# A change to a kernel

A Trainium2 kernel in Tile. Each change is traced through the code before it is run; then its result is given, and at the end why.

## The inputs

From the reference program:

~~~python
D_MODEL = 1024
BATCH = 1
SEQ = 256
DEPTH = 2
CHUNK = 64
Q_BLOCK = 128
HEAD_DIM = 64
ATTN_HEADS = D_MODEL // 128
CONV_GROUPS = D_MODEL // 256
HGRN_HEADS = D_MODEL // 256
CONV_WIDTH = 3
ATTN_W = ATTN_HEADS * HEAD_DIM
CONV_C = CONV_GROUPS * HEAD_DIM
HGRN_W = HGRN_HEADS * HEAD_DIM
D_MIX = ATTN_W + CONV_C + HGRN_W
IN_SIZES = (ATTN_W, ATTN_W, ATTN_W, ATTN_HEADS,
            CONV_C, CONV_C, CONV_C,
            HGRN_W, HGRN_W, HGRN_W, HGRN_W)
D_IN = sum(IN_SIZES)
IN_SPLITS = [int(v) for v in np.cumsum(IN_SIZES)[:-1]]
D_FF = (7 * D_MODEL) // 2
N_EXPERTS = 8
TOP_K = 2
N_DENSE = (DEPTH + 1) // 2
N_MOE = DEPTH // 2
EPS = 1e-6
FORGET_BIAS_MEAN = 3.0
MASK_VALUE = -1e30
MASK_LOG_DECAY = -1e4
TINY = 1e-30
GRID_W = 64
A_HEADS = 8
A_KV_HEADS = 2
A_GROUP = A_HEADS // A_KV_HEADS
A_HEAD_DIM = 64
AXIAL_THETA = 10000.0
B_HEADS = 8
B_QK_DIM = 32
B_V_DIM = 2 * B_QK_DIM
B_ROT_DIM = B_QK_DIM // 4
ROPE_THETA = 500000.0
C_HEADS = 8
C_Q_RANK = 384
def setup_inputs(seed=0):
    out = dict(first_inputs(seed))
    for name, value in second_inputs(seed + 1).items():
        if name != "x":
            out[name + "_2"] = value
    return out
def setup_inputs(seed=0):
    import zlib
    import numpy as np
    out = dict(_drawn_inputs(seed))
    spreads = {}
    factors = {'hgrn_lb_logits': 6.948,
     'moe_router_b': 4.407,
     'ln1_g_2': 6.103,
     'a_q_norm_2': 8.0,
     'a_k_norm_2': 8.0,
     'b_lambda_2': 5.302,
     'b_subln_2': 8.0,
     'c_q_norm_2': 8.0,
     'c_kv_norm_2': 8.0,
     'ln2_g_2': 3.248,
     'final_g_2': 2.739}
    for name, (base, spread) in spreads.items():
        noise = np.random.default_rng([zlib.crc32(name.encode()), seed]).standard_normal(out[name].shape)
        drawn = base * np.exp(spread * noise) if base else spread * noise
        out[name] = __import__('jax').numpy.asarray(drawn.astype(out[name].dtype))
    for name, factor in factors.items():
        out[name] = (out[name] * factor).astype(out[name].dtype)
    return out
~~~

## The kernel

This version passes the check below. Parts that the changes do not touch are left out, as marked.

~~~python
import math
from contextlib import ExitStack, contextmanager, nullcontext
import numpy as np
import concourse.bacc as bacc
import concourse.bass as bass
import concourse.tile as tile
from concourse import mybir
from concourse.bass_utils import run_bass_kernel_spmd
F32 = mybir.dt.float32
F32R = mybir.dt.float32r
BF16 = mybir.dt.bfloat16
I32 = mybir.dt.int32
# ... lines 13 to 17 left out
DEPTH, SEQ, D, NT = 2, 256, 1024, 2
D_FF, D_FF_2, NE, CAP = 3584, 4096, 8, 128
EPS, TINY = 1e-6, 1e-30
P = 128
# ... lines 22 to 32 left out
def pack(w, chunks, nk, k_outer=False):
    units = []
    cols = [np.concatenate([w[:, a:b] for a, b in c], axis=1) if len(c) > 1 else w[:, c[0][0]:c[0][1]]
            for c in chunks]
    ng = w.shape[0] // (nk * P)
    order = ([(c, g) for g in range(ng) for c in range(len(cols))] if k_outer
             else [(c, g) for c in range(len(cols)) for g in range(ng)])
    for c, g in order:
        u = cols[c][g * nk * P:(g + 1) * nk * P].reshape(nk, P, -1).transpose(1, 0, 2)
# ... lines 42 to 52 left out
def constants():
# ... lines 54 to 60 left out
        same = (u // (2 * m)) == (t // (2 * m))
# ... lines 62 to 70 left out
    tri8 = np.tril(np.ones((NE, NE)), -1).reshape(1, NE * NE).astype(f)
    neg = np.where(t <= u, 0.0, -1e30).astype(f)
    s = np.arange(SEQ)
# ... lines 74 to 79 left out
def layout(a):
# ... lines 81 to 91 left out
    cols.append(a["moe_router_w"][0].reshape(8, P, NE).transpose(1, 0, 2).reshape(P, 64))
    d["p_col"] = np.ascontiguousarray(np.concatenate(cols, axis=1))
    row = lambda *v: np.concatenate([x.reshape(-1) for x in v])[None, :]
    d["p_row"] = row(*[a["attn_f_bias"][l] for l in range(DEPTH)], a["moe_router_b"][0],
                     *[v for l in range(DEPTH) for v in (a["a_q_norm_2"][l], a["a_k_norm_2"][l], a["b_lambda_2"][l])],
                     d.pop("c_tri8"))
    d["p_lb"] = row(a["hgrn_lb_logits"])
# ... lines 99 to 101 left out
    for l in range(DEPTH):
# ... lines 103 to 105 left out
        d[f"w1o{l}"] = pack(a["w_out"][l], even(D, 512), 4, True)
# ... lines 107 to 111 left out
        d[f"w2br{l}"] = np.concatenate([pack(a["w_branch_2"][l, n], [c], 4) for c in even(D, 512) for n in range(3)])
        d[f"w2o{l}"] = pack(a["w_out_2"][l], even(D, 512), 4, True)
        d[f"w2f{l}"] = pack(a["w_ff1_2"][l], even(D_FF_2, 512), 4)
        d[f"w2d{l}"] = pack(a["w_ff2_2"][l], even(D, 512), 4, True)
    d["wfg"] = pack(a["ffn_w_gate"][0], even(D_FF, 512), 4)
    d["wfu"] = pack(a["ffn_w_up"][0], even(D_FF, 512), 4)
    d["wfd"] = pack(a["ffn_w_down"][0], even(D, 512), 4, True)
    for k, n in (("wmg", "moe_w_gate"), ("wmu", "moe_w_up"), ("wmd", "moe_w_down")):
        for e in range(NE):
            w = a[n][0, e]
            d[f"{k}{e}"] = pack(w, even(w.shape[1], 512), 4, k == "wmd")
# ... lines 123 to 129 stand in the diff
        self.ctx, self.tc, self.nc, self.A = ctx, tc, tc.nc, dram
        pool = lambda name, **k: ctx.enter_context(tc.tile_pool(name=name, bufs=1, **k))
        self.cp, self.xp = pool("const"), pool("xpool")
        self.wp, self.sm = pool("weights"), pool("small")
        self.plan, self.parts_of, self.on_pool, self.hold, self.skip = [], {}, False, False, 0
        self.spare, self.slow, self.pending, self.ready, self.side, self.rate, self.credit = [], None, [], {}, None, 0.0, 0.0
        self.ps, self.rows = pool("psum", space=PSUM), pool("rows")
        self.started, self.gain, self.following = None, None, ()
        self.setup()
    lb, oml, first = (), (), []
    def setup(self):
        nc, cp, A = self.nc, self.cp, self.A
        self.x = []
        for t in range(NT):
            x = self.xp.tile([P, D], F32, name=f"x{t}")
            nc.sync.dma_start(x, A["x"][t * P:(t + 1) * P, :])
            self.x.append(x)
        self.col = cp.tile([P, A["p_col"].shape[1]], F32, name="col")
# ... lines 148 to 153 left out
        n = A["p_row"].shape[1]
        self.prow = cp.tile([P, n], F32, name="row")
# ... lines 156 to 173 left out
        self.tri8 = self.prow[:, n - NE * NE:].rearrange("p (a b) -> p a b", a=NE)
    @contextmanager
    def phase(self, name, pieces=1, extra=0, probs=4, share=0.0):
        with self.tc.tile_pool(name=name, bufs=1, reuse_waits="tile") as pool, self.tc.manual_schedule(engines={PE}):
            self.pieces, self.extra, self.extra_pool, self.loads, self.probs = pieces, extra, pool, 0, probs
            self.pool_share, self.spare = share, []
            yield pool
    def unit(self, src, nk, n):
        raw = self.load(src, nk * n)
        return self.unit_parts(raw, nk, n, self.on_pool)
    def load(self, src, n):
        i = self.loads % (RAW + self.extra + len(self.spare))
        self.loads += 1
        if self.slow:
            raw = self.slow[0]
        elif i < RAW:
            raw = self.wp.tile([P, 1024], F32, name="raw", bufs=RAW)
        elif i < RAW + self.extra:
            raw = self.extra_pool.tile([P, 1024], F32, name="rawx", bufs=self.extra)
        else:
            raw = self.spare[i - RAW - self.extra]
        self.nc.sync.dma_start(raw[:, :n], src)
        return raw
# ... lines 197 to 203 stand in the diff
        cut = 0 if on_pool else int(size * (1 - self.pool_share)) // P * P
        for i, j in ((0, cut), (cut, size)) if self.pieces == 2 else ((0, size),):
            nc.scalar.activation(hi[:, i:j], raw[:, i:j], AF.Copy)
        for engine, i, j in ((nc.vector, 0, cut), (nc.gpsimd, cut, size)):
            if i < j:
                engine.tensor_sub(lo[:, i:j], raw[:, i:j], hi[:, i:j].bitcast(F32))
        return tuple(v[:, :nk * n].rearrange("p (k n) -> p k n", k=nk) for v in (hi, lo))
    def whalf(self, name, i, h, nk=4, n=512):
        if (name, i, h) in self.parts_of:
            return self.parts_of.pop((name, i, h))
        k = -(-nk // 2)
        a, b = ((0, k), (k, nk))[h]
        if (name, i, h) in self.ready:
            return self.unit_parts(self.ready.pop((name, i, h)), b - a, n, self.on_pool)
        return self.unit(self.A[name][i * P:(i + 1) * P, a * n:b * n], b - a, n)
    def follow(self, plan):
        self.plan, self.hold = list(plan)[::-1], False
        for i in range(PARTS - 1):
            self.advance()
    def advance(self, on_pool=False):
        if self.skip:
            self.skip -= 1
        elif self.plan:
            key = self.plan.pop()
            self.on_pool = on_pool
# ... lines 229 to 249 stand in the diff
        nc = self.nc
        if gain is None:
            nc.scalar.activation(dh, src, AF.Copy)
            nc.vector.tensor_sub(dl, src, dh.bitcast(F32))
        else:
            nc.scalar.activation(dh, src, AF.Copy, scale=gain)
            nc.vector.scalar_tensor_tensor(dl, src, gain, dh.bitcast(F32), op0=OP.mult, op1=OP.subtract)
    def transpose_split(self, src, X, k0, ts, gain=None):
        nc = self.nc
        n = len(src)
        p = self.psum("tp", 2).rearrange("p (k n) -> p k n", k=4)
        for i, s in enumerate(src):
            nc.tensor.transpose(p[:, i, :], s, self.ident)
        if gain is None:
            self.split(p[:, :n, :], X[0][:, k0:k0 + n, ts], X[1][:, k0:k0 + n, ts])
        else:
            for i in range(n):
                self.split(p[:, i, :], X[0][:, k0 + i, ts], X[1][:, k0 + i, ts], gain[:, i:i + 1])
# ... lines 268 to 274 left out
    def row(self, t, shape=(P, D), dt=F32):
        return self.rows.tile(list(shape), dt, name=f"row{t}", bufs=1)
    def gain_row(self, i):
        g = self.rows.tile([P, D], F32, name="gain", bufs=1)
        self.nc.scalar.dma_start(g, self.A["p_gain"][i:i + 1, :].broadcast_to([P, D]))
        return g
    def row_rms(self, src, dst, gain):
# ... lines 282 to 284 left out
        halves = [slice(i * D // 2, (i + 1) * D // 2) for i in range(2)]
        for i, c in enumerate(halves):
            nc.scalar.activation(dst[:, c], src[:, c], AF.Square, scale=D ** -0.5, accum_out=ss[:, i:i + 1])
        nc.vector.tensor_scalar(ms[:, 0:1], ss[:, 0:1], ss[:, 1:2], EPS, op0=OP.add, op1=OP.add)
        nc.gpsimd.tensor_tensor(ms[:, 1:2], ms[:, 0:1], self.nhalf[:, 0:1], op=OP.pow)
        for c in halves:
            nc.vector.scalar_tensor_tensor(dst[:, c], src[:, c], ms[:, 1:2], gain[:, c], op0=OP.mult, op1=OP.mult)
# ... lines 292 to 302 left out
    def xT(self, name="xT"):
        return tuple(self.xp.tile([P, 8, SEQ], F32R, name=name + s, bufs=1) for s in "hl")
    def norm_tile(self, t, X, gain):
        r = self.row_rms(self.x[t], self.row(t), gain)
# ... lines 307 to 311 left out
    def fetch_gain(self):
        if self.following:
            self.gain = self.gain_row(self.following[0])
    def start_norm(self):
        if self.following and self.following[1]:
            X = self.xT()
            r, out = self.norm_tile(0, X, self.gain)
            self.later(out, KN["n0"])
            self.started = X, r
    def norm_T(self, i, after=3):
        if self.started:
            (X, r0), self.started = self.started, None
        else:
            if self.gain is None:
                self.gain = self.gain_row(i)
            X = self.xT()
            r0, out = self.norm_tile(0, X, self.gain)
            out()
        r1, out = self.norm_tile(1, X, self.gain)
        self.later(out, after)
        self.gain = None
        return X, [r0, r1]
    def tok(self, t):
        return slice(t * P, (t + 1) * P)
    def gemm(self, X, name, i, nk=4, n=512, groups=2, bank=("mm", 2)):
        W = [self.wunit(name, i * groups + g, nk, n) for g in range(groups)]
        for t in range(NT):
            p = self.psum(*bank)[:, :n]
            for g in range(groups):
                self.mm(p, X, g * nk, self.tok(t), W[g], g == 0, g == groups - 1)
            yield t, p
    def later(self, fn, after=1):
        if after == 0:
            return fn()
        self.pending.append([after, fn])
    def tick(self, all_of_them=False):
        ahead = not all_of_them and not self.hold
        if ahead and not KN["pb"]:
            self.advance()
        due = []
        for p in self.pending:
            p[0] -= 1
            if p[0] <= 0 or all_of_them:
                due.append(p)
        self.pending = [p for p in self.pending if p not in due]
        for p in due:
            p[1]()
        if ahead and KN["pb"]:
            self.advance()
        if not all_of_them:
            self.credit += self.rate
            while self.side and self.credit >= 1:
                self.credit -= 1
                self.step()
    def step(self):
        if next(self.side, self) is self:
            self.side = None
    def alongside(self, steps, rate, delay=0):
        self.side, self.rate, self.credit = steps, rate, -rate * delay
    def drain(self):
        while self.side:
            self.step()
    def add_out(self, acc, t, n):
        c = slice(n * 512, (n + 1) * 512)
        self.nc.vector.tensor_add(self.x[t][:, c], acc, self.x[t][:, c])
    def out_gemm(self, Y, name, parts=((0, 1), (2, 3)), last=True, before=None):
        if last:
            self.fetch_gain()
        for qs in parts:
            W = [[self.whalf(name, q // 2 * 2 + n, q % 2) for q in qs] for n in range(2)]
            for t in range(NT):
                if before and parts[-1] == qs:
                    before(t)
                for n in range(2):
                    p = self.psum(*(("acc", 4) if last and t else ("mm", 2)))
                    for i, q in enumerate(qs):
                        self.mm(p, Y, 2 * q, self.tok(t), [W[n][i]], i == 0, i == len(qs) - 1)
                    self.add_out(p, t, n)
                if t == 0 and parts[-1] == qs and last:
                    self.start_norm()
    def ffn(self, X, pool, chunks, up_fn, down):
        acc = [[self.psum("acc", 4) for _ in range(2)] for _ in range(NT)]
        def do_down(c, H):
            W = [self.wunit(down, c * 2 + n) for n in range(2)]
            for t in range(NT):
                for n in range(2):
                    self.mm(acc[t][n], H, 0, self.tok(t), W[n], c == 0, c == chunks - 1)
                    if c == chunks - 1:
                        self.add_out(acc[t][n], t, n)
                if t == 0 and c == chunks - 1:
# ... lines 402 to 404 left out
        for c in range(chunks):
            H = tuple(pool.tile([P, 4, SEQ], F32R, name="hT" + s, bufs=2) for s in "hl")
            for t, h in up_fn(c):
                self.later(lambda t=t, h=h, H=H: self.transpose_split(
                    [h[:, i * P:(i + 1) * P] for i in range(4)], H, 0, self.tok(t)), KN["h"])
            if prev is not None:
                do_down(c - 1, prev)
            prev = H
        self.tick(True)
        do_down(chunks - 1, prev)
    def dense_ffn(self, l):
        nc = self.nc
        with self.phase(f"ffn{l}", extra=5, share=KN["pf"]) as pool:
            X, _ = self.norm_T(2 * l + 1)
# ... lines 419 to 429 left out
    def relu_ffn(self, l):
        nc = self.nc
        with self.phase(f"ff2{l}", extra=5, share=KN["pf"]) as pool:
            X, _ = self.norm_T(5 + 2 * l)
# ... lines 434 to 484 left out
    def mixer1(self, l):
        nc, ps, sm = self.nc, self.ps, self.sm
        with self.phase(f"mix{l}", pieces=2, probs=3, share=KN["pm"]) as pool:
            tl = lambda name, shape, dt=F32, bufs=1, tag=None: pool.tile(shape, dt, name=name, tag=tag or name, bufs=bufs)
            X, _ = self.norm_T(2 * l, KN["nm"])
            lfh, lfl, rk, rq, rv, dc, av, sz, sn, sf = ({} for _ in range(10))
            name = f"w1b{l}"
            szg = self.rows.tile([P, NT, 512], F32, name="gain", bufs=1)
# ... lines 493 to 530 left out
            def decay_sums():
# ... lines 532 to 536 left out
                d = sm.tile([P, NT, 8], F32, name="dc")
                nc.vector.tensor_copy(d, p)
                for t in range(NT):
                    dc[t] = d[:, t, :]
            self.later(decay_sums, KN["dc"])
# ... lines 542 to 547 left out
            Y = self.xT("yT")
            kT, qT = tl("kT", [66, 8, SEQ]), tl("qT", [66, 8, SEQ])
            def finish(y, k0, scale=None):
                g = y.rearrange("p t g d -> p (t g) d")
                self.group_rms(g, 8, pool, g)
                if scale is not None:
# ... lines 554 to 556 left out
                for t in range(NT):
                    self.later(lambda t=t: self.transpose_split(
                        [self.flat(y[:, t], 2 * i, 2 * i + 2) for i in range(2)], Y, k0, self.tok(t),
                        self.g_out[l][:, k0:k0 + 2]), KN["fin"] + t)
# ... lines 561 to 563 left out
            for which, dst, gain in ((1, kT, self.g_k[l]), (2, qT, self.gq[l])):
                for t, p in self.gemm(X, name, which):
                    n = tl("qkn", [P, 8, 66], bufs=3, tag="tok")
                    self.group_rms(p.rearrange("p (h d) -> p h d", h=8), 8, pool, n[:, :, 0:64])
                    if which == 1:
                        nc.vector.memset(n[:, :, 64:65], 1.0)
                        nc.vector.tensor_scalar(n[:, :, 65:66], dc[t].unsqueeze(2), -1.0, None, op0=OP.mult)
                    else:
                        nc.vector.tensor_copy(n[:, :, 64:65], dc[t].unsqueeze(2))
                        nc.vector.memset(n[:, :, 65:66], 1.0)
                    self.later(lambda n=n, t=t, dst=dst, gain=gain: self.heads_T(
                        dst, [n[:, h, :] for h in range(8)], t, gain[:66], 66), KN["qk"])
                if which == 1:
                    self.alongside(hgrn(), KN["rH"], KN["dH"])
# ... lines 578 to 580 left out
            self.drain()
            self.alongside(self.fox(l, pool, qT, kT, av, Y), KN["rF"], KN["dF"])
# ... lines 583 to 601 left out
            self.drain()
            self.tick(True)
# ... lines 604 to 624 left out
    def softmax_rows(self, L, nh, S, pool, sums, name="prob", scale=1.0):
        nc, sm = self.nc, self.sm
        L = L[:, :nh * S].rearrange("p (h s) -> p h s", h=nh)
        nm = sm.tile([P, 4], F32, name="nm", bufs=3)[:, :nh]
        nc.vector.tensor_reduce(nm, L, axis=AX.X, op=OP.max, negate=True)
        if scale != 1.0:
            nc.vector.tensor_scalar(nm, nm, scale, None, op0=OP.mult)
        pr = pool.tile([P, 512], F32, name=name, bufs=self.probs)[:, :nh * S].rearrange("p (h s) -> p h s", h=nh)
        for i in range(nh):
            nc.scalar.activation(pr[:, i, :], L[:, i, :], AF.Exp, bias=nm[:, i:i + 1], scale=scale,
                                 accum_out=sums[:, i:i + 1])
        return pr
    def probs_T(self, blocks, pool, k):
# ... lines 638 to 640 left out
        for i, b in enumerate(blocks):
# ... lines 642 to 648 left out
    def fox(self, l, pool, qT, kT, av, Y):
# ... lines 650 to 652 left out
        for k in range(len(steps) + 2):
            if k > 1:
# ... lines 655 to 662 left out
                if h0 + 4 // (t + 1) == 8:
                    ya = self.over_sums(o[t], sums[t], pool)
                    self.group_rms(ya, 8, pool, ya)
                    self.later(lambda ya=ya, t=t: self.transpose_split(
                        [self.flat(ya, 2 * i, 2 * i + 2) for i in range(4)], Y, 0, self.tok(t), self.g_out[l][:, 0:4]),
                        KN["ya"])
# ... lines 669 to 688 left out
    def hgrn(self, l, pool, lfh, lfl, rk, rq, rv, y_r):
        nc = self.nc
        qk, R, At, Ax = {}, {}, {}, {}
        for c in range(2):
            cs = slice(c * P, (c + 1) * P)
# ... lines 694 to 697 left out
            qk[c] = pool.tile([P, 4, P], F32, name="qkT", bufs=2)
            nc.scalar.activation(qk[c], tp, AF.Copy)
            for t in range(NT):
                E = R[c, t] = pool.tile([P, 8, P], F32, name="tree", bufs=2) if c else self.row(t, (P, 8, P))
                for half in range(2):
                    dp = self.psum("acc", 4)
                    m = self.seg[:, t + 4 * half:t + 4 * half + 4, :]
                    nc.tensor.matmul(dp, lfh[t][:, cs], m, start=True, stop=False)
                    nc.tensor.matmul(dp, lfl[t][:, cs], m, start=False, stop=True)
                    nc.scalar.activation(E[:, 4 * half:4 * half + 4, :], dp.rearrange("p (k n) -> p k n", k=4),
                                         AF.Exp)
                x = 0 if t == 0 else 7
                nc.vector.tensor_mul(E[:, x, :], E[:, x, :], qk[c][:, 2 if t == 0 else 1, :])
                for j in range(7):
                    for up in range(2):
                        v = lambda a: a.rearrange("p (b u m) -> p b u m", u=2, m=1 << j)[:, :, up, :]
                        e = v(E[:, j + 1 - t, :])
                        nc.vector.tensor_mul(e, e, v(qk[c][:, t if up else 2 + t, :]))
                yield
        for c in range(2):
            At[c] = pool.tile([P, 4, P], F32, name="At", bufs=2)
            Ax[c] = pool.tile([P, 2, P], F32, name="Ax", bufs=2)
            for jj in range(-1, 7, 2):
                for h in range(2):
                    hs = slice(64 * h, 64 * h + 64)
                    lp = self.psum("acc", 4).rearrange("p (j t n) -> p j t n", j=2, t=2)
                    for j in (jj, jj + 1):
                        for t in range(NT):
                            a, b = ((qk[c][hs, 2 + t, :], qk[c][hs, t, :]) if j < 0
# ... lines 727 to 737 left out
            for h in range(2):
                hs = slice(64 * h, 64 * h + 64)
                xp = self.psum("tp", 2)[:, :P]
                nc.tensor.matmul(xp, R[c, 0][hs, 0, :], R[c, 1][hs, 7, :], start=True, stop=True)
                nc.scalar.activation(Ax[c][:, h, :], xp, AF.Copy)
            yield
        o = [self.psum("acc", 4)[:, :256].rearrange("p (h d) -> p h d", h=4) for _ in range(NT)]
        for i in range(4):
            c, h = divmod(i, 2)
            v = slice(i * 64, (i + 1) * 64)
# ... lines 748 to 753 left out
    def moe(self, l):
        nc, sm, A = self.nc, self.sm, self.A
        with self.phase("moe", extra=8, share=KN["pe"]) as pool:
            spare = self.ahead.tile([P, 4, D], F32, name="spare", tag="qT", bufs=1)
            self.spare = [spare[:, i, :] for i in range(4)]
# ... lines 759 to 761 left out
            X, h = self.norm_T(2 * l + 1, KN["n1"])
            H, gate, pos = {}, {}, {}
            most, most_i = (pool.tile([P, 1], t, name=n) for n, t in (("most", F32), ("mosti", I32)))
            lg, gates = (pool.tile([P, NT, NE], F32, name=n) for n in ("lg", "gates"))
            mask = pool.tile([P, NT, NE], BF16, name="mask")
            small = lambda name, shape: pool.tile(shape, F32, name=name, bufs=2)
            def route():
                w = pool.tile([P, 8, 2, NE], F32R, name="wrouter")
                self.split(self.w_router, w[:, :, 0, :], w[:, :, 1, :])
                for t in range(NT):
                    p = self.psum("tp", 2)
                    for k in range(8):
                        a, b = (v[:, k, self.tok(t)] for v in X)
                        nc.tensor.matmul(p[:, :2 * NE], a, w[:, k].rearrange("p a e -> p (a e)"), start=k == 0, stop=False)
                        nc.tensor.matmul(p[:, :NE], b, w[:, k, 0, :], start=False, stop=k == 7)
                    nc.vector.tensor_add(lg[:, t], p[:, :NE], self.prow[:, 16:24])
                    nc.vector.tensor_add(lg[:, t], lg[:, t], p[:, NE:2 * NE])
                    others = lg[:, t].unsqueeze(2).to_broadcast([P, NE, NE])
                    own = lg[:, t].unsqueeze(1).to_broadcast([P, NE, NE])
                    gt, eq = small("gt", [P, NE, NE]), small("eq", [P, NE, NE])
# ... lines 782 to 785 left out
                    rank = small("rank", [P, NE])
# ... lines 787 to 789 left out
                    if t == 1:
                        nm = small("rnm", [P, NT])
                        nc.vector.tensor_reduce(nm, lg, axis=AX.X, op=OP.max, negate=True)
                        for i in range(NT):
                            nc.scalar.activation(gates[:, i], lg[:, i], AF.Exp, bias=nm[:, i:i + 1])
                        self.advance(KN["u1"])
                    H[t] = tuple(pool.tile([P, D], F32R, name=f"h{t}{s}") for s in "hl")
# ... lines 797 to 801 left out
                for t in range(NT):
                    p = self.psum("tp", 2)[:, :NE]
# ... lines 804 to 806 left out
                    pos[t] = pool.tile([P, NE], F32, name=f"pos{t}")
# ... lines 808 to 810 left out
                self.advance(KN["u2"])
            def weigh():
                s = small("rsm", [P, NT])
                nc.vector.tensor_mul(gates, gates, mask)
                nc.vector.tensor_reduce(s, gates, axis=AX.X, op=OP.add)
                nc.vector.reciprocal(s, s)
                nc.vector.tensor_tensor(gates, gates, s.unsqueeze(2).to_broadcast([P, NT, NE]), op=OP.mult)
                for t in range(NT):
                    gate[t] = gates[:, t]
                p = self.psum("tp", 2)[:, :NE]
# ... lines 821 to 832 stand in the diff
                self.overflow(pool, H, gate, pos)
            self.fetch_gain()
            with self.tc.manual_schedule(engines=OTHERS):
                self.skip = KN["sk"]
                self.experts(pool, H, gate, pos, range(2, NE))
    def overflow(self, pool, H, gate, pos):
        nc = self.nc
        later = [pool.tile([P, NE], F32, name=f"later{t}") for t in range(NT)]
        for t in range(NT):
# ... lines 842 to 850 stand in the diff
    def fetch_ahead(self, n):
        for key in self.plan[::-1][:n]:
            name, i, h = key
            self.ready[key] = self.load(self.A[name][i * P:(i + 1) * P, h * 1024:(h + 1) * 1024], 1024)
    def expert_plan(self):
        chunks = D_FF // 512
        chunk = lambda e, k, u: [(f"wm{k}{e}", 2 * u + i, h) for i in range(2) for h in range(2)]
        return [x for e in range(NE) for c in range(chunks + 1)
                for x in ((chunk(e, "g", c) + chunk(e, "u", c) if c < chunks else [])
                          + (chunk(e, "d", c - 1) if c else []))] + self.first
    def first_weights(self):
        self.plan, self.hold = self.expert_plan()[::-1], True
        self.advance()
        for i in range(PARTS - 2):
            self.later(self.advance, KN["fw"] + i)
    def experts(self, pool, H, gate, pos, span, dense=None, route=None, weigh=None):
        nc = self.nc
# ... lines 868 to 874 stand in the diff
                    nc.vector.tensor_scalar(oh[t][:, i * P:(i + 1) * P], self.iota, pos[t][:, e + i:e + i + 1],
                                            None, op0=OP.is_equal)
            yield
            for f in range(0, 8, 2):
                p = self.psum(*(("acc", 4) if dense and e == 0 and f % 4 else ("tp", 2))).rearrange(
                    "p (k n) -> p k n", k=2)
                for k in range(2):
                    for t in range(NT):
                        for s in range(2):
                            nc.tensor.matmul(p[:, k, :], H[t][s][:, (f + k) * P:(f + k + 1) * P], oh[t],
                                             start=t == 0 and s == 0, stop=t == 1 and s == 1)
                self.split(p, x[0][:, f:f + 2, :], x[1][:, f:f + 2, :])
                yield
            for i in range(2):
                o = ohT[e + i] = pool.tile([P, NT, P], F32R, name="ohT", bufs=3)
                p = self.psum("tp", 2)
                for t in range(NT):
                    nc.tensor.transpose(p[:, t * P:(t + 1) * P], oh[t][:, i * P:(i + 1) * P].bitcast(F32), self.ident)
                nc.vector.tensor_copy(o, p[:, :SEQ].rearrange("p (t n) -> p t n", t=2))
                g = gs[e + i] = pool.tile([P, 1], F32, name="gs", bufs=3)
                p = self.psum("tp", 2)[:, :NE]
                for t in range(NT):
                    nc.tensor.matmul(p, oh[t][:, i * P:(i + 1) * P].bitcast(F32), gate[t], start=t == 0, stop=t == 1)
                nc.vector.tensor_copy(g, p[:, e + i:e + i + 1])
                yield
        def scatter(e, ye, t, n, i=None):
            p = self.psum("mm", 2)
            for s in range(2):
                nc.tensor.matmul(p, ohT[e][:, t, :], ye[s][:, n if i is None else i, :], start=s == 0, stop=s == 1)
            self.add_out(p, t, n)
        def dense_gate():
            hs = []
            def keep(t, p):
                if t == 0:
                    weigh()
                    hs.extend(self.row(s, (P, NT, 512), F32R) for s in range(2))
                self.split(p, hs[0][:, t, :], hs[1][:, t, :])
            for t, p in self.gemm(dense, "wmg0", 0):
                if t == 0:
                    self.later(lambda p=p: keep(0, p), 4)
            keep(1, p)
            for i in range(3):
                self.step()
# ... lines 918 to 923 stand in the diff
                    nc.tensor.matmul(p, one_hot[0][t][:, :P], hs[s][:, t, :], start=t == 0 and s == 0,
                                     stop=t == 1 and s == 1)
            return p
        def routed():
            yield from route()
            yield from gather(0)
        if dense:
            self.alongside(routed(), 1)
        else:
            self.alongside(gather(span[0]), 1)
            for _ in range(KN["g0"]):
                self.step()
        for e in span:
            if self.slow and e and e % 2 == 0:
                self.alongside(gather(e), 1)
                self.drain()
            ts = self.tok(e % 2)
            acc = [self.psum("acc", 4) for _ in range(2)]
            def down(c, Hc, n):
# ... lines 943 to 950 stand in the diff
                    pg = self.psum("mm", 2)
                    for g in range(2):
                        self.mm(pg, X[e], 4 * g, ts, self.wunit(f"wmg{e}", 2 * c + g), g == 0, g == 1)
                sg = pool.tile([P, 512], F32, name="esilu", bufs=2)
                nc.scalar.activation(sg, pg, AF.Silu)
                pu = self.psum("mm", 2)
                for g in range(2):
                    self.mm(pu, X[e], 4 * g, ts, self.wunit(f"wmu{e}", 2 * c + g), g == 0, g == 1)
                h = pool.tile([P, 512], F32, name="ehid", bufs=2)
                Hc = tuple(pool.tile([P, 4, P], F32R, name="ehT" + s, bufs=2) for s in "hl")
# ... lines 961 to 985 stand in the diff
                continue
            for n in range(2):
                down(chunks - 1, prev, n)
            ye = tuple(self.row(s, (P, NT, 512), F32R) for s in range(2))
            for n in range(2):
                self.split(acc[n], ye[0][:, n, :], ye[1][:, n, :], gs[e])
            for t in range(NT):
                for n in range(2):
                    self.later(lambda e=e, ye=ye, t=t, n=n: scatter(e, ye, t, n), KN["sc"] + 2 * t + n)
        self.tick(True)
# ... lines 996 to 1046 left out
    def heads_T(self, dst, blocks, t, scale=None, rows=P):
        nc = self.nc
        for g in range(0, len(blocks), 4):
            b = blocks[g:g + 4]
            tp = self.psum("tp", 2).rearrange("p (k n) -> p k n", k=4)
            for i, s in enumerate(b):
                nc.tensor.transpose(tp[:rows, i, :], s, self.ident)
            o = lambda a: a[:rows, g:g + len(b), self.tok(t)]
            if isinstance(dst, tuple):
                self.split(tp[:rows, :len(b), :], o(dst[0]), o(dst[1]), scale)
            else:
                nc.scalar.activation(o(dst), tp[:rows, :len(b), :], AF.Copy, scale=1.0 if scale is None else scale)
    def parts(self, n, stationary, pool):
        nc = self.nc
        s = pool.tile([P, 8, 3, 32], F32R, name="parts", tag="gate", bufs=3)
        hi, lo = (s[:, :, 0:2, :], s[:, :, 2, :]) if stationary else (s[:, :, 0:3:2, :], s[:, :, 1, :])
        scale = 32 ** -0.5 if stationary else 1.0
        nc.scalar.activation(hi, n.unsqueeze(2).to_broadcast([P, 8, 2, 32]), AF.Copy, scale=scale)
        nc.vector.scalar_tensor_tensor(lo, n, scale, s[:, :, 0, :].bitcast(F32), op0=OP.mult, op1=OP.subtract)
        return s
    def parts_T(self, dst, s, g0, t):
        nc = self.nc
        for g in (0, 4):
# ... lines 1070 to 1072 left out
            if g:
                nc.scalar.activation(dst[:, g0 + g:g0 + g + 4, self.tok(t)], tp[:96], AF.Copy)
            else:
                nc.vector.tensor_copy(dst[:, g0 + g:g0 + g + 4, self.tok(t)], tp[:96])
    def flat(self, a, lo, hi):
        return a[:, lo:hi, :].rearrange("p a b -> p (a b)")
    def mixer2(self, l):
        nc, sm = self.nc, self.sm
        with self.phase(f"att{l}", pieces=2, share=KN["pa"]) as pool:
            tl = lambda name, shape, dt=F32, bufs=1, tag=None: (
                self.ahead if (tag or name) == "qT" else pool).tile(shape, dt, name=name, tag=tag or name, bufs=bufs)
            with self.tc.manual_schedule(engines=OTHERS) if self.parts_of else nullcontext():
                X, _ = self.norm_T(4 + 2 * l, KN["na"])
                tab, nlam, gsub = self.params2(l, pool)
            wa, wb = f"w2a{l}", f"w2b{l}"
            Y = self.xT("yT")
            low = tuple(tl("low" + s, [P, 5, SEQ], F32R) for s in "hl")
            cqT, ckvT = tuple(v[:, 0:3, :] for v in low), tuple(v[:, 3:5, :] for v in low)
            kaT = tuple(tl("kaT" + s, [P, 1, SEQ], F32R) for s in "hl")
            qaT = tl("qaT", [P, 2, 4, SEQ], F32R, tag="wide0")
            qaT = (qaT[:, 0], qaT[:, 1])
            kr, va = {}, {}
            for t, p in self.gemm(X, wb, 0, bank=("acc", 4)):
                n = self.low_rms(p[:, 0:256], 256, pool)
                self.later(lambda n=n, t=t: self.transpose_split(
                    [n[:, i * P:(i + 1) * P] for i in range(2)], ckvT, 0, self.tok(t), self.g_ckv[l]), KN["low"])
# ... lines 1099 to 1101 left out
                self.later(lambda n=n, t=t: self.transpose_split([self.flat(n, 0, 2)], kaT, 0, self.tok(t)), KN["axk"])
            for t, p in self.gemm(X, wb, 1, bank=("acc", 4)):
                n = self.axial(p, 8, tab[:, t, 0:2, :], pool)
                self.later(lambda n=n, t=t: self.transpose_split(
                    [self.flat(n, 2 * j, 2 * j + 2) for j in range(4)], qaT, 0, self.tok(t)), KN["axq"])
            for t, p in self.gemm(X, wa, 0, n=416, bank=("acc", 4)):
                n = self.low_rms(p[:, 0:384], 384, pool)
                self.later(lambda n=n, t=t: self.transpose_split(
                    [n[:, i * P:(i + 1) * P] for i in range(3)], cqT, 0, self.tok(t), self.g_cq[l]), KN["low"])
                kr[t] = tl(f"kr{t}", [P, 1, 32])
                self.rotate(kr[t], p[:, 384:416].unsqueeze(1), self.rope_c[:, t, :], 1, 16, pool)
            qbT, kbT = (tl(n, [96, 16, SEQ], F32R, tag=g) for n, g in (("qbT", "qT"), ("kbT", "kT")))
            def values():
                v = self.rows.tile([P, NT, 8, 64], F32, name="gain", bufs=1)
                return [v[:, t] for t in range(NT)]
            vb = values()
            for which, dst in ((2, qbT), (3, kbT)):
                for t, p in self.gemm(X, wb, which):
                    n = tl("qb", [P, 16, 32], tag="tok", bufs=3)
# ... lines 1121 to 1123 left out
                    for g in (0, 8):
                        s = self.parts(n[:, g:g + 8], which == 2, pool)
                        self.later(lambda s=s, t=t, dst=dst, g=g: self.parts_T(dst, s, g, t), KN["qb"] + g // 8)
                if which == 2:
                    pick = lambda a, kv, j: tuple(v[64 * kv:64 * kv + 64, j, :] for v in a)
                    self.alongside(self.attend(pool, [
                        [(pick(qaT, kv, j + i), pick(kaT, kv, 0), va, kv, 4 * kv + j + i) for i in range(2)]
                        for kv in range(2) for j in (0, 2)], Y, 0), KN["rA"])
            for t, p in self.gemm(X, wb, 4):
                nc.scalar.activation(vb[t], p.rearrange("p (h d) -> p h d", h=8), AF.Copy)
            merged = tl("merged", [P, NT, D], tag="wide0")
            def merge(n, c, src, k0):
                cs = slice(c * 512, (c + 1) * 512)
# ... lines 1137 to 1141 left out
                W = self.wunit(f"w2br{l}", c * 3 + n)
                for t in range(NT):
                    p = self.psum("mm", 2)
                    self.mm(p, src, k0, self.tok(t), W, True, True)
# ... lines 1146 to 1149 left out
            self.drain()
            self.alongside(self.attend_diff(nlam, gsub, pool, qbT, kbT, vb, Y, 4), KN["rB"], KN["dB"])
            for c in range(2):
                merge(0, c, Y, 0)
            self.drain()
            qT, kT = (tl(n, [96, 2, 8, SEQ], F32R) for n in ("qT", "kT"))
            qT, kT = (tuple(a[:, i] for i in range(2)) for a in (qT, kT))
            v = values()
            qc = [tl("qc", [P, 8, 96], tag="tok", bufs=3) for t in range(NT)]
            for c in range(2):
                for t, p in self.gemm(cqT, f"w2q{l}", c, nk=3, n=384, groups=1):
                    p = p.rearrange("p (h d) -> p h d", h=4)
                    h = slice(4 * c, 4 * c + 4)
                    nc.scalar.activation(qc[t][:, h, 0:64], p[:, :, 0:64], AF.Copy)
                    self.rotate(qc[t][:, h, 64:96], p[:, :, 64:96], self.rope_c[:, t, :], 4, 16, pool)
                    if c == 1:
                        self.later(lambda t=t: self.heads_T(
                            qT, [qc[t][:, h, :] for h in range(8)], t, 96 ** -0.5, 96), KN["qc"])
            W = self.wunit(f"w2kv{l}", 0, 2, 1024)
            for t in range(NT):
                kc = tl("kc", [P, 8, 96], tag="tok", bufs=3)
                for c in range(2):
                    p = self.psum("mm", 2)
                    self.mm(p, ckvT, 0, self.tok(t), W, True, True, 512 * c, 512)
                    p = p.rearrange("p (h d) -> p h d", h=4)
                    h = slice(4 * c, 4 * c + 4)
                    nc.scalar.activation(kc[:, h, 0:64], p[:, :, 0:64], AF.Copy)
                    nc.vector.tensor_copy(v[t][:, h, :], p[:, :, 64:128])
                nc.vector.tensor_copy(kc[:, :, 64:96], kr[t].to_broadcast([P, 8, 32]))
                self.later(lambda kc=kc, t=t: self.heads_T(kT, [kc[:, h, :] for h in range(8)], t, None, 96), KN["kc"])
            yc = tuple(tl("ycT" + s, [P, 5, SEQ], F32R, tag="low" + s) for s in "hl")
            self.alongside(self.attend(pool, [
                [tuple(tuple(a[:, h + i, :] for a in b) for b in (qT, kT)) + (v, h + i, h + i) for i in range(2)]
                for h in range(0, 8, 2)], yc, 0), KN["rC"], KN["dC"])
            for c in range(2):
                merge(1, c, Y, 4)
            self.drain()
            M = self.xT("yT")
# ... lines 1188 to 1192 left out
            for c in range(2):
                merge(2, c, yc, 0)
                for t in range(NT):
                    self.later(lambda t=t, c=c: merged_T(t, c), KN["mT"] + t)
# ... lines 1197 to 1204 left out
    def logits(self, q, k, t):
        L = self.psum("acc", 4)
        for i in range(2):
            o = L[:, i * SEQ:(i + 1) * SEQ]
            pairs = ([(q[i][0], k[i][0]), (q[i][0], k[i][1]), (q[i][1], k[i][0])] if isinstance(q[i], tuple)
                     else [(q[i], k[i])])
            for n, (a, b) in enumerate(pairs):
                self.nc.tensor.matmul(o, a[:, self.tok(t)], b, start=n == 0, stop=n == len(pairs) - 1)
        return L
    def attend(self, pool, pairs, Y, k0):
# ... lines 1215 to 1217 left out
        for k in range(NT * n + 2):
            if k > 1:
# ... lines 1220 to 1223 left out
                for i, (_, _, v, hv, h) in enumerate(pairs[j]):
                    for s in range(NT):
                        nc.tensor.matmul(o[t][:, h, :], pT[:, 2 * i + s, :], v[s][:, hv, :], start=s == 0, stop=s == 1)
                if j == n - 1:
                    y = self.over_sums(o[t], sums[t], pool)
                    self.later(lambda y=y, t=t: self.transpose_split(
                        [self.flat(y, 2 * i, 2 * i + 2) for i in range(4)], Y, k0, self.tok(t)), KN["y2"])
# ... lines 1231 to 1233 left out
            if k < NT * n:
# ... lines 1235 to 1240 left out
                probs[k] = self.softmax_rows(L, 2, SEQ, pool, sums[t][:, h0:h0 + 2])
# ... lines 1242 to 1249 left out
    def attend_diff(self, nlam, gsub, pool, qT, kT, v, Y, k0):
        nc, sm = self.nc, self.sm
        probs, o, sums = {}, {}, {}
        for k in range(NT * 8 + 4):
            if k > 4 and k % 2:
# ... lines 1255 to 1261 left out
                if h0 == 6:
                    y = self.over_sums(o[t], sums[t][:, :, 0], pool)
                    self.group_rms(y, 8, pool, y)
                    self.later(lambda y=y, t=t: self.diff_T(y, Y, k0, t, gsub), KN["yd"])
# ... lines 1266 to 1268 left out
            if k < NT * 8:
# ... lines 1270 to 1275 left out
                pr = self.softmax_rows(L, 2, SEQ, pool, sums[t][:, h, :])
# ... lines 1277 to 1282 left out
    def diff_T(self, y, Y, k0, t, gain):
# ... lines 1284 to 1286 left out
        self.split(tp, Y[0][:, k0:k0 + 4, self.tok(t)], Y[1][:, k0:k0 + 4, self.tok(t)], gain)
    def final(self, out):
        g = self.gain or self.gain_row(8)
        for t in range(NT):
            self.nc.sync.dma_start(out[t * P:(t + 1) * P, :], self.row_rms(self.x[t], self.row(t), g))
STAGES = [("mix", 0), ("ffn", 0), ("mix", 1), ("moe", 1), ("att", 0), ("ff2", 0), ("att", 1), ("ff2", 1), ("fin", 0)]
def emit(tc, dram, out, stages=STAGES):
    with ExitStack() as ctx:
# ... lines 1295 to 1297 left out
        gains = {"mix": 0, "ffn": 1, "moe": 1, "att": 4, "ff2": 5, "fin": 8}
        then = {a: (gains[b[0]] + 2 * b[1], b[0] != "fin", b[0]) for a, b in zip(stages, stages[1:])}
        if ("att", 0) in stages:
            e.first = [("w2b0", i, h) for i in range(2) for h in range(2)]
# ... lines 1302 to 1311 left out
        with ExitStack() as scope:
            e.ahead = scope.enter_context(tc.tile_pool(name="ahead", bufs=1, reuse_waits="tile"))
# ... lines 1314 to 1324 left out
        if stages[-1][0] == "fin":
# ... lines 1326 to 1329 left out
def kernel(**inputs):
# ... lines 1331 to 1333 left out
    dram = {k: nc.dram_tensor(f"in_{k}_dram", v.shape, mybir.dt.from_np(v.dtype), kind="ExternalInput").ap()
# ... lines 1335 to 1341 left out
~~~

## The check

Each version is built for the chip and then run in the instruction-level simulator with its race detector on. The run must end, and the outputs must be finite and agree with the reference within bounds. A version can fail by a data race, a semaphore race, a deadlock, NaN or inf, wrong values, a read of memory that it has not written, or a refusal by the build. The simulator fills memory that was never written with NaN and refuses most reads of bytes that still belong to an earlier tile. Tile gives a tile its slot at its first write; tiles of one tag take their slots in the order in which the code first writes them, while other ready work may be reordered; a deadlock over slots is found when the kernel is built.

## Change 1, to the kernel above

~~~diff
--- before.py
+++ after.py
@@ -123,7 +123,7 @@
     d["x"] = np.ascontiguousarray(a["x"][0])
     return d
 RAW, PARTS = 4, 5
-KN = {"na": 3, "nm": 3, "sk": 1, "pb": 1, "fa": 4, "g0": 3, "n0": 3, "n1": 3, "gr": 0.3, "fw": 1, "u1": 0, "u2": 1, "u34": (1, 0),"em": 1, "eh": 3, "sc": 1, "h": 2, "pm": 0.5, "pa": 0.5, "pe": 0.25, "pf": 0, "dc": 5, "fin": 4, "qk": 5, "ya": 4, "rH": 1.6, "dH": 1, "rF": 0.75, "dF": 2, "low": 5, "axk": 7, "axq": 7, "qb": 5, "qc": 4, "kc": 3, "dB": 3, "dC": 3, "mT": 2, "y2": 3, "yd": 5, "rA": 0.63, "rB": 0.95, "rC": 0.48}
+KN = {"gn": 1, "na": 3, "nm": 3, "sk": 1, "pb": 1, "fa": 4, "g0": 3, "n0": 3, "n1": 3, "gr": 0.3, "fw": 1, "u1": 0, "u2": 1, "u34": (1, 0),"em": 1, "eh": 3, "sc": 1, "h": 2, "pm": 0.5, "pa": 0.5, "pe": 0.25, "pf": 0, "dc": 5, "fin": 4, "qk": 5, "ya": 4, "rH": 1.6, "dH": 1, "rF": 0.75, "dF": 2, "low": 5, "axk": 7, "axq": 7, "qb": 5, "qc": 4, "kc": 3, "dB": 3, "dC": 3, "mT": 2, "y2": 3, "yd": 5, "rA": 0.63, "rB": 0.95, "rC": 0.48}
 OTHERS = {mybir.EngineType.DVE, mybir.EngineType.Activation, mybir.EngineType.Pool}
 class Emitter:
     def __init__(self, ctx, tc, dram):
@@ -197,7 +197,7 @@
     def unit_parts(self, raw, nk, n, on_pool=False):
         nc, wp = self.nc, self.wp
         if self.slow:
-            hi, lo = (v[:, self.loads % 2, :] for v in self.slow[1:])
+            hi, lo = self.slow[1:]
         else:
             hi, lo = (wp.tile([P, 1024], F32R, name=g, bufs=PARTS) for g in ("whi", "wlo"))
         size = nk * n
@@ -229,21 +229,23 @@
             self.parts_of[key] = self.whalf(*key)
             self.on_pool = False
     def wunit(self, name, i, nk=4, n=512):
-        return [self.whalf(name, i, h, nk, n) for h in range(2)]
+        half = lambda h: self.whalf(name, i, h, nk, n)
+        return [lambda h=h: half(h) for h in range(2)] if self.slow else [half(h) for h in range(2)]
     def mm(self, out, X, k0, ts, W, first, last, c0=0, n=None):
         nc = self.nc
         xh, xl = X
-        W = [(wh, wl, k) for wh, wl in W for k in range(wh.shape[1])]
-        for i, (wh, wl, k) in enumerate(W):
-            w = slice(c0, c0 + (wh.shape[2] if n is None else n))
-            f, l = first and i == 0, last and i == len(W) - 1
-            a, b = xh[:, k0 + i, ts], xl[:, k0 + i, ts]
-            h, o = wh[:, k, w], wl[:, k, w]
-            nc.tensor.matmul(out, a, h, start=f, stop=False)
-            nc.tensor.matmul(out, a, o, start=False, stop=False)
-            nc.tensor.matmul(out, b, h, start=False, stop=l)
-            if k == wh.shape[1] - 1:
-                self.tick()
+        for j, w in enumerate(W):
+            wh, wl = w() if callable(w) else w
+            for k in range(wh.shape[1]):
+                c = slice(c0, c0 + (wh.shape[2] if n is None else n))
+                f, l = first and j + k == 0, last and j == len(W) - 1 and k == wh.shape[1] - 1
+                a, b = xh[:, k0, ts], xl[:, k0, ts]
+                h, o = wh[:, k, c], wl[:, k, c]
+                nc.tensor.matmul(out, a, h, start=f, stop=False)
+                nc.tensor.matmul(out, a, o, start=False, stop=False)
+                nc.tensor.matmul(out, b, h, start=False, stop=l)
+                k0 += 1
+            self.tick()
     def psum(self, name, bufs):
         return self.ps.tile([P, 512], F32, name=name, bufs=bufs)
     def split(self, src, dh, dl, gain=None):
@@ -821,12 +823,12 @@
                 for t in range(NT):
                     nc.tensor.matmul(p, onesb, mask[:, t], start=t == 0, stop=t == 1)
                 nc.vector.tensor_reduce(most, p, axis=AX.X, op=OP.max)
+                nc.vector.tensor_copy(most_i, most)
             with self.tc.manual_schedule(engines=OTHERS):
                 if not self.plan:
                     self.follow(self.expert_plan())
                     self.hold = True
                 self.experts(pool, H, gate, pos, range(2), X, route, weigh)
-                nc.vector.tensor_copy(most_i, most)
                 self.fetch_ahead(KN["fa"])
             n = nc.values_load(most_i[0:1, 0:1], min_val=0, max_val=SEQ)
             with self.tc.If(n > CAP):
@@ -842,9 +844,7 @@
             nc.vector.tensor_scalar(later[t], pos[t], float(-CAP), None, op0=OP.add)
         kept = self.plan, self.parts_of, self.ready, self.loads
         self.plan, self.parts_of, self.ready = [], {}, {}
-        parts = self.xT("xT")
-        self.slow = (self.rows.tile([P, D], F32, name="gain", bufs=1),
-                     *(v.rearrange("p k n -> p (k n)").rearrange("p (a n) -> p a n", a=2) for v in parts))
+        self.slow = self.rows.tile([P, D], F32, name="gain", bufs=1), self.row(0, dt=F32R), self.row(1, dt=F32R)
         self.experts(pool, H, gate, later, range(NE))
         self.slow = None
         self.plan, self.parts_of, self.ready, self.loads = kept
@@ -868,7 +868,7 @@
         chunks = D_FF // 512
         X, ohT, gs, one_hot = {}, {}, {}, {}
         def gather(e):
-            x = X[e] = X[e + 1] = self.xT("xT" if e % 4 and not self.slow else "yT")
+            x = X[e] = X[e + 1] = self.xT("yT")
             oh = one_hot[e] = [pool.tile([P, SEQ], F32R, name=f"oh{t}", bufs=2) for t in range(NT)]
             for t in range(NT):
                 for i in range(2):
@@ -918,6 +918,8 @@
                 if i < 2:
                     self.advance(KN["u34"][i])
             self.hold, self.rate = False, KN["gr"]
+            self.spare += [self.xp.tile([P, 8, SEQ], F32, name="xT" + s, bufs=1).rearrange(
+                "p (a k) n -> p a (k n)", a=2)[:, a] for s in "hl" for a in range(2)]
             p = self.psum("mm", 2)
             for t in range(NT):
                 for s in range(2):
@@ -943,8 +945,6 @@
                 self.mm(acc[n], Hc, 0, slice(0, P), self.wunit(f"wmd{e}", c * 2 + n), c == 0, c == chunks - 1)
             prev = None
             for c in range(chunks):
-                if c == 2 and e % 2 and e != span[-1] and not self.slow:
-                    self.alongside(gather(e + 1), 0.3)
                 if dense and e == 0 and c == 0:
                     pg = dense_gate()
                 else:
@@ -961,25 +961,29 @@
                 self.later(lambda h=h, pu=pu, sg=sg: nc.vector.tensor_mul(h, pu, sg), KN["em"])
                 self.later(lambda h=h, Hc=Hc: self.transpose_split(
                     [h[:, k * P:(k + 1) * P] for k in range(4)], Hc, 0, slice(0, P)), KN["eh"])
+                if c == chunks - 1 and e % 2 and e != span[-1] and not self.slow:
+                    self.alongside(gather(e + 1), KN["gn"])
                 if prev is not None:
                     for n in range(2):
                         down(c - 1, prev, n)
                 prev = Hc
-            self.drain()
+            if self.slow or e == span[-1]:
+                self.drain()
             self.tick(True)
-            if e == NE - 1:
-                self.later(lambda: setattr(self, "skip", 1), 4)
+            if self.slow or e == NE - 1:
+                if not self.slow:
+                    self.later(lambda: setattr(self, "skip", 1), 4)
                 for n in range(2):
                     down(chunks - 1, prev, n)
-                    if n == 1:
+                    if n == 1 and not self.slow:
                         self.advance(True)
                     ye = tuple(pool.tile([P, 1, 512], F32R, name="yl" + s, tag=s, bufs=2) for s in ("esilu", "ehid"))
                     self.split(acc[n], ye[0][:, 0, :], ye[1][:, 0, :], gs[e])
                     for t in range(NT):
-                        if n == 0:
+                        if n == 0 and not self.slow:
                             self.later(lambda ye=ye, t=t: scatter(e, ye, t, 0, 0))
                         else:
-                            scatter(e, ye, t, 1, 0)
+                            scatter(e, ye, t, n, 0)
                             if t == 0 and not self.slow:
                                 self.start_norm()
                                 self.advance(True)
~~~

### Trace

1. Hunks in order.
- `KN` gains `"gn": 1`.
- `unit_parts`, slow path: `hi, lo = self.slow[1:]`, with no parity index.
- `wunit` returns lambdas in slow mode, and `mm` calls them and advances `k0` itself.
- `most_i` copy moves into `weigh`.
- `overflow`: `self.slow` becomes the `gain` row plus `row0` and `row1` as F32R.
- `gather` always writes `xT("yT")`.
- `dense_gate` appends four views of `xp` tiles named `xTh`/`xTl` (bufs=1) to `self.spare`.
- The expert loop starts the next gather at `c == chunks - 1`, drains only for slow or the last expert, and sends every slow expert down the half-wise output branch.

2. Does `mm` keep its indices? Old: `k0 + i`, with i running over all halves. New: `k0 += 1` after each k. For nk=4 the halves are 2+2, giving k0..k0+3. For nk=3 they are 2+1, giving k0..k0+2. Start is set at `j + k == 0` only. Stop needs the last j and `k == wh.shape[1] - 1`. The tick follows each half, as before. A non-slow element is a tuple, so `callable(w)` is false. Same matmul stream.

3. Slow weights: can one hi/lo buffer serve? `half(h)` runs just before its own matmuls, so half 0's six matmuls are traced before half 1's DMA into `slow[0]` and its ACT/DVE writes into `slow[1:]`. These are repeated writes of one tile in program order, so Tile records the write-after-read edges. The views `[:, :nk * n]` have 2*512 = 1024 columns, equal to D. Eager lists would have destroyed half 0, but the lambdas avoid that. Slow mode leaves `row0`/`row1` alone otherwise: `ye` now comes from `pool` under tags `esilu`/`ehid`, while `self.row(s)` in the other branch is `rowh`/`rowl`. The norm rows were consumed by `route` before overflow.

4. `most_i`: `nc.vector.tensor_copy(most_i, most)` directly follows the reduce that writes `most`. `values_load(most_i[0:1, 0:1], ...)` is traced later, after the first `experts` call, in which `keep` calls `weigh()`. Written before read.

5. The single `yT` for gathers: may gather(e+1) overwrite X too early? At e=1 `e != span[-1]` is false in the first call, so no gather starts. The second call starts gather(2) after all reads of X[0] and X[1]. At e=3, c=6, the gate and up `mm` calls of that chunk are traced before `alongside(gather(e + 1), KN["gn"])`, and the first `next` occurs in a later tick. Expert 3 reads X no more.

6. Is that gather complete when expert 4 begins? Its yields number 1 + 4 + 2 = 7. At rate 1, `down(c - 1)` for n=0,1 gives 4 ticks, so steps 1 to 4. `tick(True)` adds no credit. `down(chunks - 1)` gives 4 more. Step 7 finishes the `gs` copy and step 8 clears `side`. X[4] is complete before expert 4's first matmul. `ohT` has bufs=3: ohT[5] follows ohT[2], whose scatter ran in expert 3's early ticks. This closes.

7. Start of the second span: three steps give the one-hots, f=0 and f=2, hence k 0..3. The two ticks of g=0 then bring f=4 and f=6 before g=1 reads k 4..7.

8. Is the dense `xT` dead when `dense_gate` reuses it? Its readers are `route` and the `dense` gemm. The hs matmul after the hunk reads `one_hot[0]`, which `gather(0)` makes only after `yield from route()` ends. Both readers are therefore traced earlier, and the old contents cause no conflict.

9. How many tiles does the append make? The line is `[self.xp.tile([P, 8, SEQ], F32, name="xT" + s, bufs=1).rearrange(...)[:, a] for s in "hl" for a in range(2)]`. The `tile()` call stands inside the element expression, so it is evaluated for each (s, a). That is four calls:
- spare[4] = half 0 of tile A (`xTh`)
- spare[5] = half 1 of tile B (`xTh`)
- spare[6] = half 0 of tile C (`xTl`)
- spare[7] = half 1 of tile D (`xTl`)

Each tag has one slot. A and B are different tiles competing for the same slot, although the halves used are disjoint. The existing `spare` from `qT` calls `tile` once and slices it afterwards, which is a different pattern.

10. Ring by hand. `i = self.loads % (RAW + self.extra + len(self.spare))` is modulo 4+8+8 = 20. i=16 does `raw = self.spare[4]`, the first write of A. i=17 writes B for the first time, i=18 C, i=19 D. Twenty loads later i=16 writes A again, then ACT and DVE read it. Each expert uses 7 chunks × 3 matrices × 4 halves = 84 loads, so the ring turns about four times per expert and many times across the span. A's accessors therefore include loads after B's first write, and B's include loads between A's.

11. Can the slot pass from A to B? A tile's release depends on all its accessors. B's first DMA at the load with i=17 needs A's release, which needs the conversion of A at the next i=16 load. That conversion is an ACT `activation` and a DVE (or Pool) subtract, traced after the conversion of B's load. Under `manual_schedule(engines=OTHERS)` and PE order, those engines keep program order, and the later conversion's `whi`/`wlo` slots (PARTS = 5) also need the matmuls that use B's weights first. B's conversion waits for B's DMA, the DMA for A's release, and the release for a conversion behind B's. That is a cycle. If the counter reaches 17 before 16 after the modulus changes, the roles of A and B swap and the cycle remains. Reordering of the sync DMAs cannot help, since the release itself lies beyond the cycle.

12. Could the slot change hands earlier? If A were released before its later accesses, the next load through spare[4] would land in a slot that now belongs to B. That alternative is less likely than the slot cycle.

13. Weighing. The `mm` rewrite, the lambda weights, the moved copy and the retimed gather all close. The repeated `tile()` call in the comprehension does not: two live tiles per one-slot tag, used alternately. This is met when the schedule is built, before any simulated value. The forecast is a deadlock over slots, with a stale-tile read as the lesser possibility.

Verdict before the run: it deadlocks (chance of passing: 6 in 100).

### Result

The version deadlocked.

~~~text
DeadlockException: Deadlock detected!
Tile xTh_5273 (needed by I-5493, InstDMACopy from kernel.py::195) is waiting for a slot of tag 'xTh' (without tag= or offset=, a tile's tag is its name) of pool 'xpool' (bufs=1); all of that tag's slots are held by xTh_5272.
Tile xTl_5275 (needed by I-5524, InstDMACopy from kernel.py::195) is waiting for a slot of tag 'xTl' (without tag= or offset=, a tile's tag is its name) of pool 'xpool' (bufs=1); all of that tag's slots are held by xTl_5274.
Tile raw_5811 (needed by I-5812, InstDMACopy from kernel.py::195) is waiting for a slot of tag 'raw' (without tag= or offset=, a tile's tag is its name) of pool 'weights' (bufs=4); all of that tag's slots are held by raw_5537, raw_5550, raw_5563, raw_5576.
Tile rawx_5871 (needed by I-5872, InstDMACopy from kernel.py::195) is waiting for a slot of tag 'rawx' (without tag= or offset=, a tile's tag is its name) of pool 'moe' (bufs=8); all of that tag's slots are held by rawx_5592, rawx_5605, rawx_5618, rawx_5631, rawx_5648, rawx_5661, rawx_5681, rawx_5694.
If the tiles on a line above must be live at the same time, raise bufs= for their tag or give some of them another tag.
  line 1341, in kernel: with tile.TileContext(nc) as tc:
~~~

## Trying a fix

Step 9 names the fault and steps 10 and 11 its cycle: `xTh_5272` and `xTl_5274` are tiles A and C holding their tags' single slots, and `xTh_5273` and `xTl_5275` are B and D. The `raw_5811` and `rawx_5871` lines are likely loads stalled behind that cycle.

~~~diff
--- before.py
+++ after.py
@@ -919,6 +919,7 @@
                     self.advance(KN["u34"][i])
             self.hold, self.rate = False, KN["gr"]
-            self.spare += [self.xp.tile([P, 8, SEQ], F32, name="xT" + s, bufs=1).rearrange(
-                "p (a k) n -> p a (k n)", a=2)[:, a] for s in "hl" for a in range(2)]
+            halves = [self.xp.tile([P, 8, SEQ], F32, name="xT" + s, bufs=1).rearrange(
+                "p (a k) n -> p a (k n)", a=2) for s in "hl"]
+            self.spare += [v[:, a] for v in halves for a in range(2)]
             p = self.psum("mm", 2)
             for t in range(NT):
~~~

One tile per tag now gives both of its halves, so the load ring needs no second slot and no space is added. The risk is `start_norm`, which takes `xT` again in the last expert. With four weights likely fetched before the phase, experts make 668 loads, last reaching ring places 16 to 19 at loads 656 to 659; the following `first` loads take places 8 to 11. Those reads precede the norm, so a pass is likely. Chance of passing: 85 in 100.

The patched version passed the check.

The run confirms that one tile per tag, sliced into halves, closes the slot cycle, and no second fault showed; the patched version was not run on a chip. The patch cures the fault for the check and gives up nothing of the change. The forecast's 668 loads rest on a guess at left-out lines, marked there as likely; a pass does not prove that count. The printed code shows no second place to mend.

## Why change 1 failed

The rule that decides is one live tile per slot: a tile of a one-slot tag can be written only once the earlier tile's accesses are all done, and a ring that comes back to the earlier tile puts some of them behind the later one. It comes from Tile's slot allocation. Before the change `dense_gate` added no spares, and those in `moe` were four slices of one tile.

On a chip. The build stops while the instructions are being ordered, so no program exists and nothing reaches a chip.

The trace in hindsight. The forecast was right. Step 9 decided it by counting `tile()` calls against one-slot tags, and steps 10 and 11 carried it through the ring.

The result settles step 12's doubt: the slot was not handed over early, and the stale-tile refusal did not come. Step 3's remark that the norm rows were "consumed by `route` before overflow" rests partly on left-out lines. Step 3 is also wrong that `self.row(s)` in the other branch is `rowh`/`rowl`: there `s` runs over `range(2)`, so the tiles are `row0` and `row1`, the tags that `self.slow` now takes. This does no harm, because every slow expert leaves by `continue` before that branch, and the `tick(True)` that ends the earlier `experts` call has already traced the scatters that read those rows.

The failing build reached no simulation, so steps 2 to 8 were not run there. The patched version keeps those edits and passes with them in the simulator.

To carry over. When a change adds tiles to a reused buffer ring, in a comprehension or otherwise, count how often `tile()` is evaluated per tag against `bufs`, and check whether an earlier tile of that tag is used again after a later one's first write.
